# A change to a kernel

A Trainium2 kernel in raw Bass. Each change is traced through the code before it is run; then its result is given, and at the end why.

## The inputs

From the reference program:

~~~python
D_MODEL = 1024
BATCH = 1
SEQ = 256
DEPTH = 2
A_WIDTH = D_MODEL // 2
A_HEAD_DIM = 128
A_HEADS = A_WIDTH // A_HEAD_DIM
A_CHUNK = 64
B_WIDTH = D_MODEL - A_WIDTH
B_HEAD_DIM = 64
B_HEADS = B_WIDTH // B_HEAD_DIM
B_CONFIGS = ((128, 1), (512, 4), (2048, 16))
EVEN_IN = 5 * A_WIDTH + 3 * B_WIDTH
C_HEADS = 8
C_HEAD_DIM = D_MODEL // C_HEADS // 2
C_Q_BLOCK = 128
ODD_IN = 3 * D_MODEL
D_FF = 2816
N_EXPERTS = 8
TOP_K = 2
ROPE_THETA = 10000.0
LN_EPS = 1e-5
RMS_EPS = 1e-5
MASK_VALUE = -1e30
MIN_FORGET = 1e-30
DEEPNORM_ALPHA = (2 * DEPTH) ** 0.25
DEEPNORM_BETA = (8 * DEPTH) ** -0.25
N_EVEN = (DEPTH + 1) // 2
N_ODD = DEPTH // 2
F32 = jnp.float32
kernel_name = 'hybrid_hgrn2_dilated_diffattn_moe_encoder'
_drawn_inputs = setup_inputs
def setup_inputs(seed: int = 0) -> dict:
    key = jax.random.key(seed)
    keys = iter(jax.random.split(key, 32))
    D = D_MODEL
    beta = DEEPNORM_BETA
    def normal(shape, scale):
        return jax.random.normal(next(keys), shape, F32) * scale
    def gain(shape):
        return 1.0 + normal(shape, 0.02)
    even_cols = jnp.concatenate([jnp.ones((3 * A_WIDTH,), F32), jnp.full((A_WIDTH,), beta, F32),
                                 jnp.ones((A_WIDTH + 2 * B_WIDTH,), F32), jnp.full((B_WIDTH,), beta, F32)])
    odd_cols = jnp.concatenate([jnp.ones((2 * D,), F32), jnp.full((D,), beta, F32)])
    return {
        'x': normal((BATCH, SEQ, D), 1.0),
        'ev_w_in': normal((N_EVEN, D, EVEN_IN), D ** -0.5) * even_cols,
        'ev_lb_logits': normal((N_EVEN, A_WIDTH), 0.5),
        'ev_hgrn_norm': gain((N_EVEN, A_HEAD_DIM)),
        'ev_w_out': normal((N_EVEN, D, D), beta * D ** -0.5),
        'ev_ln1_g': gain((N_EVEN, D)),
        'ev_ln1_b': normal((N_EVEN, D), 0.02),
        'ev_w1': normal((N_EVEN, D, D_FF), beta * D ** -0.5),
        'ev_w3': normal((N_EVEN, D, D_FF), beta * D ** -0.5),
        'ev_w2': normal((N_EVEN, D_FF, D), beta * D_FF ** -0.5),
        'ev_ln2_g': gain((N_EVEN, D)),
        'ev_ln2_b': normal((N_EVEN, D), 0.02),
        'od_w_in': normal((N_ODD, D, ODD_IN), D ** -0.5) * odd_cols,
        'od_lambda': normal((N_ODD, 4, C_HEAD_DIM), 0.1),
        'od_subln': gain((N_ODD, 2 * C_HEAD_DIM)),
        'od_w_out': normal((N_ODD, D, D), beta * D ** -0.5),
        'od_ln1_g': gain((N_ODD, D)),
        'od_ln1_b': normal((N_ODD, D), 0.02),
        'od_router': normal((N_ODD, D, N_EXPERTS), D ** -0.5),
        'od_w1': normal((N_ODD, N_EXPERTS, D, D_FF), beta * D ** -0.5),
        'od_w3': normal((N_ODD, N_EXPERTS, D, D_FF), beta * D ** -0.5),
        'od_w2': normal((N_ODD, N_EXPERTS, D_FF, D), beta * D_FF ** -0.5),
        'od_ln2_g': gain((N_ODD, D)),
        'od_ln2_b': normal((N_ODD, D), 0.02),
    }
def setup_inputs(seed=0):
    import zlib
    import numpy as np
    out = dict(_drawn_inputs(seed))
    spreads = {}
    factors = {'ev_hgrn_norm': 8.0,
     'ev_ln2_g': 2.701,
     'od_lambda': 8.0,
     'od_subln': 37.427,
     'od_ln1_g': 7.564,
     'od_ln1_b': 16.445,
     'od_ln2_g': 22.649,
     'od_ln2_b': 23.264,
     'ev_ln2_b': 2.831}
    for name, (base, spread) in spreads.items():
        noise = np.random.default_rng([zlib.crc32(name.encode()), seed]).standard_normal(out[name].shape)
        drawn = base * np.exp(spread * noise) if base else spread * noise
        out[name] = __import__('jax').numpy.asarray(drawn.astype(out[name].dtype))
    for name, factor in factors.items():
        out[name] = (out[name] * factor).astype(out[name].dtype)
    return out
~~~

## The kernel

This version passes the check below. Parts that the changes do not touch are left out, as marked.

~~~python
import math
from contextlib import ExitStack
import numpy as np
import concourse.bass as bass
from concourse import mybir
ALU = mybir.AluOpType
ACT = mybir.ActivationFunctionType
AX_X = mybir.AxisListType.X
F32 = mybir.dt.float32
F32R = mybir.dt.float32r
U8 = mybir.dt.uint8
I32 = mybir.dt.int32
P = 128
S, D = 256, 1024
NT = S // P
KD = D // P
# ... lines 17 to 21 left out
NE = 8
# ... lines 23 to 32 left out
NB = 512
UB = 6
TILE = 3 * NB
NH = FF - (UB - 1) * NB
GT = 4
RAW = 2 * GT
G_SQ = [(2, NB)] * GT
THIRDS = ((0, 3), (3, 3), (6, 2))
UP_END = (6, 12, 18, 24, 30, 33)
# ... lines 42 to 66 left out
def constants():
# ... lines 68 to 80 left out
    before = np.broadcast_to((e[None, :] < e[:, None]).astype(np.float32).reshape(1, -1), (P, NE * NE))
# ... lines 82 to 88 left out
def trunk(nc, a, c, out):
    with ExitStack() as ctx:
        sem = lambda name: ctx.enter_context(nc.semaphore(name))
# ... lines 92 to 106 left out
        whi = [own(f"whi{i}", [P, TILE], F32R) for i in range(GT)]
        wlo = [own(f"wlo{i}", [P, TILE], F32R) for i in range(GT)]
        x = own("x", [P, NT, D])
        xT_at = cur[0]
        xT_hi = own("xT_hi", [P, KD, S], F32R)
        xT_lo = own("xT_lo", [P, KD, S], F32R)
        small = own("small", [P, 3, P])
        ident, earlier, slots = small[:, 0, :], small[:, 1, :], small[:, 2, :]
        rope = own("rope", [P, NT, 2, BD // 2])
        stat = own("stat", [P, NT, 2, 6])
        mv = own("mv", [P, NT, 2])
        ln_rs = own("ln_rs", [P, NT])
        neg_half = own("neg_half", [P, 8])
        router = own("router", [P, KD, NE])
        before = own("before", [P, NE, NE])
# ... lines 122 to 174 left out
        xn, m2 = at("xn", [P, NT, D], F32, after_gains)
# ... lines 176 to 181 left out
        pick, m9 = at("pick", [P, NT, P], F32, m8)
# ... lines 183 to 185 left out
        xT_f, m14 = at("xT_f", [P, KD, S], F32, m5)
        route, m16 = at("route", [P, 12, NT, NE], F32, m13)
        cmp, m17 = at("cmp", [P, 2, NT, NE, NE], F32, m16)
        ones, m19 = at("ones", [P, P], F32, m17)
        seat, m20 = at("seat", [P, NT, 2 * NE], F32, m19)
# ... lines 191 to 202 left out
        psum = ctx.enter_context(nc.psum_tensor("psum", [P, 8, 512], F32))
        raw_full = [sem(f"raw_full{i}") for i in range(RAW)]
        late_full = sem("late_full")
        hi_done, lo_done, tile_used = sem("hi_done"), sem("lo_done"), sem("tile_used")
        const_in, small_in, band_in, lb_in = sem("const_in"), sem("small_in"), sem("band_in"), sem("lb_in")
        x_in = [sem(f"x_in{t}") for t in range(NT)]
        lev_in, vec_in, gain_in, rope_in = (sem(n) for n in ("lev_in", "vec_in", "gain_in", "rope_in"))
        dve_link, pool_link = sem("dve_link"), sem("pool_link")
        t_ps, t_hi, t_lo = sem("t_ps"), sem("t_hi"), sem("t_lo")
        in_act, in_dve = sem("in_act"), sem("in_dve")
        ln_mv, ln_rstd = sem("ln_mv"), sem("ln_rstd")
        ln_done0, ln_done1, mix_done = sem("ln_done0"), sem("ln_done1"), sem("mix_done")
        up_silu, up_h = sem("up_silu"), sem("up_h")
        ht_ps, ht_hi, ht_lo = sem("ht_ps"), sem("ht_hi"), sem("ht_lo")
        g_sig, g_k, g_f, g_ln, g_hi, g_lo, g_lev = (sem(n) for n in ("g_sig", "g_k", "g_f", "g_ln", "g_hi", "g_lo", "g_lev"))
        gate_c = sem("gate_c")
        lb_e, lb_d = sem("lb_e"), sem("lb_d")
        rope_done = sem("rope_done")
        bt_ps, bt_act, bt_dve, bq_ps, bq_move = (sem(n) for n in ("bt_ps", "bt_act", "bt_dve", "bq_ps", "bq_move"))
        b_s, b_nm, b_p, b_n, b_tp, b_te, b_av = (sem(n) for n in ("b_s", "b_nm", "b_p", "b_n", "b_tp", "b_te", "b_av"))
        ht2_ps, ht2_act, ht2_dve = sem("ht2_ps"), sem("ht2_act"), sem("ht2_dve")
        e_ps, e_exp, e_qk, s_ps, s_copy, s_mask, o_ps = (sem(n) for n in ("e_ps", "e_exp", "e_qk", "s_ps", "s_copy", "s_mask", "o_ps"))
        r_sq, r_ms, r_rs = (sem(n) for n in ("r_sq", "r_ms", "r_rs"))
        rope2_pool = sem("rope2_pool")
# ... lines 227 to 234 stand in the diff
        rows_in, y_sent, back_in0, back_in1, back_used = (sem(n) for n in ("rows_in", "y_sent", "back_in0", "back_in1", "back_used"))
        m_silu, m_h, m_tp, m_thi, m_tlo, m_yhi, m_ylo, m_sc, m_acc = (
            sem(n) for n in ("m_silu", "m_h", "m_tp", "m_thi", "m_tlo", "m_yhi", "m_ylo", "m_sc", "m_acc"))
        on_kept, heads_out = sem("on_kept"), sem("heads_out")
        ones_set, sub_in, lm_in, lam_s, vec_zero = (sem(n) for n in ("ones_set", "sub_in", "lm_in", "lam_s", "vec_zero"))
        rows_done, out_sent = sem("rows_done"), sem("out_sent")
        def turned_at(i):
            return 4 * i if i < 2 else 4 * i - 2
# ... lines 243 to 255 left out
        def by_bank(xT, b):
            return xT[:, 4 * (b % 2):4 * (b % 2) + 4, (b // 2) * P:(b // 2 + 1) * P]
        def rawv(par, j, kc, n):
            return raw[GT * par + j][:, 0:kc * n].rearrange("p (k n) -> p k n", n=n)
        def load_group(sp, q, par, shapes, srcs, first=False):
# ... lines 261 to 264 left out
        def split_hi(act, q, par, shapes, js=range(GT), first=False, into=whi, since=1, twice=0):
            for j in js:
                kc, n = shapes[j]
                act.wait_ge(raw_full[GT * par + j], 16 * (q + 1) + 16 * twice * loads_twice(GT * par + j))
                if not first:
                    act.wait_ge(tile_used, 2 * GT * q + GT * (par - since) + j + 1)
                nc.scalar.copy(into[j][:, 0:kc * n], raw[GT * par + j][:, 0:kc * n]).then_inc(hi_done, 1)
        def split_lo(dve, q, par, shapes, js=range(GT), high=whi, into=wlo):
            for j in js:
                kc, n = shapes[j]
                dve.wait_ge(hi_done, 2 * GT * q + GT * par + j + 1)
                nc.vector.tensor_tensor(into[j][:, 0:kc * n], raw[GT * par + j][:, 0:kc * n],
                                        high[j][:, 0:kc * n].bitcast(F32), ALU.subtract).then_inc(lo_done, 1)
# ... lines 278 to 284 left out
        def high_part(act, q0, m, i, from_late=False, behind_late=False, into=None, free=GT):
            if from_late:
                act.wait_ge(late_full, 16 * len(IN_LATE))
            else:
                act.wait_ge(raw_full[i % RAW], landed(q0, m, i) - (16 if behind_late and i % RAW in [l % RAW for l in IN_LATE] else 0))
            if free:
                act.wait_ge(tile_used, RAW * q0 + i + 1 - free)
            n = N_ROWS[i % N_FF] * NB
            src = late[i] if from_late else raw[i % RAW]
            nc.scalar.copy((whi if into is None else into)[i % GT][:, 0:n], src[:, 0:n]).then_inc(hi_done, 1)
        def low_part(dve, q0, i, from_late=False, high=None, into=None):
            dve.wait_ge(hi_done, RAW * q0 + i + 1)
            n = N_ROWS[i % N_FF] * NB
            src = late[i] if from_late else raw[i % RAW]
            nc.vector.tensor_tensor((wlo if into is None else into)[i % GT][:, 0:n], src[:, 0:n],
                                    (whi if high is None else high)[i % GT][:, 0:n].bitcast(F32), ALU.subtract).then_inc(lo_done, 1)
        def ff_products(pe, q0, i, rows):
            pe.wait_ge(lo_done, RAW * q0 + i + 1)
            w_h, w_l = tile_row(whi[i % GT], i), tile_row(wlo[i % GT], i)
# ... lines 304 to 310 left out
        def group_used(q, par):
            return 2 * GT * q + GT * (par + 1)
        def tile_products(pe, q, par, j, kc, n, k0, lhs, outs, first_k, last_k):
            pe.wait_ge(lo_done, 2 * GT * q + GT * par + j + 1)
            hi, lo = lhs
            for kk in range(kc):
                k = k0 + kk
                w_h = whi[j][:, kk * n:(kk + 1) * n]
                w_l = wlo[j][:, kk * n:(kk + 1) * n]
# ... lines 320 to 324 left out
        Q_IN, Q_OUT, Q_UP, Q_DN, Q_IN2, Q_OUT2, Q_MOE = 0, 4, 5, 9, 11, 14, 15
# ... lines 326 to 360 left out
        TURNS = [(0, 4, 6, 1), (4, 4, 7, 2), (8, 4, 6, 3), (12, 4, 7, 4), (16, 4, 6, 5), (20, 2, 3, None)]
# ... lines 362 to 379 left out
        def q_moe(n):
            return Q_MOE + 6 * n
# ... lines 382 to 424 left out
        def _(pool):
            n_link = [0]
            def link(ins):
                n_link[0] += 1
                ins.then_inc(pool_link, 1)
                pool.wait_ge(pool_link, n_link[0])
# ... lines 431 to 443 left out
            def rotate(src, t, tmp, done):
                n = src.shape[1] // 32
                both = src.rearrange("p (n c) -> p n c", c=32)
# ... lines 447 to 491 left out
            pool.dma_start(sent[P:NE * P, :].rearrange("(r p) d -> p r d", p=P),
                           rows[:, None, :].broadcast_to([P, NE - 1, D])).then_inc(zero_out, 16)
# ... lines 494 to 509 left out
            nc.gpsimd.tensor_tensor(sq2, on2, on2, ALU.mult).then_inc(h_sq, 1)
            for g in range(3):
                pool.wait_ge(h_ms, g + 1)
                rsqrt(*(group_stat(v, g).rearrange("p t h -> p (t h)") for v in (hrs, hms)), 1.0 / AD).then_inc(h_pw, 1)
            ln_rsqrt(2)
            pool.wait_ge(ln_done1, 3)
            nc.gpsimd.memset(ones[:], 1.0).then_inc(ones_set, 1)
# ... lines 517 to 523 stand in the diff
                                        xn[:, i % NT, :], None).then_inc(sent_out, 16)
            pool.wait_ge(sent_out, 32 * NT)
            def load_rows(e):
                if e > 1:
                    pool.wait_ge(m_ga, 2 * e)
# ... lines 529 to 536 left out
            pool.wait_ge(m_ga, 2 * NE)
            for i in range(2 * NT):
                if i >= 2:
                    pool.wait_ge(back_used, i - 1)
                pool.indirect_dma_start(y_out[:] if i % 2 else rows[:], None, done_rows,
                                        bass.IndirectOffsetOnAxis(ap=row_from[:, i:i + 1], axis=0)).then_inc(back_in1 if i % 2 else back_in0, 16)
            ln_rsqrt(3)
        @block.scalar
        def _(act):
            def transposed_hi(i, bs=range(4)):
# ... lines 547 to 554 stand in the diff
                nc.scalar.copy(dst[:, 0, bass.ds(col, NB)], psum[:, 2 * par, :]).then_inc(in_act, 1)
                if to_end:
                    split_hi(act, *nxt, G_SQ, js=LATE, twice=twice)
            def even_block(b):
                q, par = Q_IN + b // 2, b % 2
                nxt = (q, 1) if par == 0 else (q + 1, 0)
                in_block(q, par, proj, b * NB, nxt, to_end=b < 7)
# ... lines 562 to 653 left out
            for b in range(UB):
                first = UP_END[b - 1] if b else 0
# ... lines 656 to 701 left out
            def move_maps(h):
# ... lines 703 to 705 left out
                nc.scalar.copy(aT[h % 2][:].rearrange("p s t -> p (s t)"), psum[:, 4 + h % 2, :]).then_inc(c_te, 1)
            map_exps(0)
            map_exps(1)
            for h in range(CH):
# ... lines 710 to 712 left out
                if h == 3:
                    act.wait_ge(c_av, 4)
                    nc.scalar.copy(on2, psum[:, 6:8, :].rearrange("p t (h c) -> p t h c", h=4)).then_inc(on_kept, 1)
# ... lines 716 to 718 left out
            for t in range(NT):
                act.wait_ge(t_ps, turned_at(4) + t + 1)
                nc.scalar.copy(by_bank(xT_hi, 2 * t), psum[:, 4 + t, :].rearrange("p (k s) -> p k s", s=P)).then_inc(t_hi, 1)
            act.wait_ge(c_av, 8)
            act.wait_ge(h_ms, 1)
            nc.scalar.activation(sq2[:, :, 0:2], psum[:, 3, :].rearrange("p (t h c) -> p t h c", t=NT, h=2), ACT.Square).then_inc(r_sq, 1)
            def mixed_hi(g):
                act.wait_ge(t_ps, turned_at(4) + 2 + g)
                nc.scalar.copy(turned_heads(xT_hi, g), psum[:, 3 + g, :]).then_inc(t_hi, 1)
            mixed_hi(1)
# ... lines 729 to 740 stand in the diff
                for b in range(2):
                    act.wait_ge(m_ga, 2 * n + b + 1)
                    nc.scalar.copy(xe_hi[:, 4 * b:4 * b + 4, :].rearrange("p k s -> p (k s)"), psum[:, 4 + b, :]).then_inc(m_ga_hi, 1)
            def keep_map(n):
                act.wait_ge(m_gt, n - NE + 2)
                nc.scalar.copy(put[:], psum[:, 7, 2 * P:4 * P]).then_inc(m_put_r, 1)
                nc.scalar.copy(slot_gate[:], psum[:, 7, 0:1]).then_inc(m_put_r, 1)
            def turn_hi(n, g):
                k0, kc, bank, _ = TURNS[g]
                act.wait_ge(m_tp, 6 * n + g + 1)
                nc.scalar.copy(hTe_hi[:, k0:k0 + kc, :].rearrange("p k s -> p (k s)"), psum[:, bank, 0:kc * P]).then_inc(m_thi, 1)
# ... lines 752 to 755 left out
            def block_e(n, b, tile0=0, last=False, again=False):
                end = tile0 + UP_END[b]
                high_parts(n, range((tile0 + UP_END[b - 1] if b else tile0) + GT, end + GT - 1), last, again)
                act.wait_ge(tile_used, RAW * q_moe(n) + end)
                act.wait_ge(m_h, UB * n + tile0 // N_FF * UB + b + 1)
# ... lines 761 to 763 left out
            def expert(n, last, again=False):
# ... lines 765 to 773 left out
                for half, first, end in ((0, N_UP + GT, HALF0_END), (1, HALF0_END + GT - 1, N_FF)):
                    high_parts(n, range(first, end + GT - 1), last, again)
                    act.wait_ge(tile_used, RAW * q_moe(n) + end)
# ... lines 777 to 780 left out
                    else:
                        act.wait_ge(y_sent, 16 * (n + 1))
                        nc.scalar.copy(y_out[:, cols], psum[:, 2 * half, :]).then_inc(m_yhi, 1)
                if not last:
                    high_parts(n, [N_FF + GT - 1], last, again)
# ... lines 786 to 792 stand in the diff
            expert(NE - 1, True)
            act.wait_ge(more_set, 1)
            flag = act.value_load(more[0:1, 0:1], min_val=0, max_val=1)
            with act.If(flag):
                with act.Fori(NE, 2 * NE) as n:
# ... lines 798 to 803 left out
        def _(dve):
            n_link = [0]
            def link(ins):
                n_link[0] += 1
                ins.then_inc(dve_link, 1)
                dve.wait_ge(dve_link, n_link[0])
            def transposed_lo(i, bs=range(4)):
                for b in bs:
                    dve.wait_ge(t_hi, moved_at(i) + b + 1)
                    nc.vector.tensor_tensor(by_bank(xT_lo, b), psum[:, 4 + b, :].rearrange("p (k s) -> p k s", s=P),
                                            by_bank(xT_hi, b).bitcast(F32), ALU.subtract).then_inc(t_lo, 1)
            def residual(bank, half, t):
                v = x[:, t, half * NB:(half + 1) * NB]
                link(nc.vector.scalar_tensor_tensor(v, v, ALPHA, psum[:, bank + t, :], ALU.mult, ALU.add))
# ... lines 818 to 828 stand in the diff
            def end_and_begin(i, q, bank, rest=None):
                dve.wait_ge(rows_done, i + 1)
                residual(bank, 1, 0)
                mean_var(0)
                normalize(i, 0)
                dve.wait_ge(tile_used, group_used(q, 1))
                residual(bank, 1, 1)
                mean_var(1)
                transposed_lo(i + 2, (0, 1))
                normalize(i, 1)
# ... lines 839 to 859 stand in the diff
                nc.vector.tensor_copy(dst[:, 1, bass.ds(col, NB)], psum[:, 2 * par + 1, :]).then_inc(in_dve, 1)
                if to_end:
                    split_lo(dve, *nxt, G_SQ, js=LATE)
            def even_block(b):
                q, par = Q_IN + b // 2, b % 2
                in_block(q, par, proj, b * NB, (q, 1) if par == 0 else (q + 1, 0), to_end=b < 7)
            sBv = sB[:].rearrange("p t (d c) -> p (t d) c", d=2)
            sAv = sA[:].rearrange("p t (d c) -> p (t d) c", d=2)
            lb = lbs[:, 0:1, :].broadcast_to([P, 4, 512])
            one_lb = lbs[:, 1:2, :].broadcast_to([P, 4, 512])
# ... lines 870 to 875 left out
            nc.vector.tensor_tensor(lbs[:, 0, :], lbs[:, 0, :], lbs[:, 0, :], ALU.subtract).then_inc(lb_d, 1)
# ... lines 877 to 884 left out
            nc.vector.tensor_tensor(sBv, sBv, one_lb, ALU.mult).then_inc(g_k, 1)
# ... lines 886 to 1010 left out
            for b in range(UB):
                first = UP_END[b - 1] if b else 0
# ... lines 1013 to 1093 left out
            def mixed_lo(g):
                dve.wait_ge(t_hi, moved_at(4) + 2 + g)
                nc.vector.tensor_tensor(turned_heads(xT_lo, g), psum[:, 3 + g, :], turned_heads(xT_hi, g).bitcast(F32),
                                        ALU.subtract).then_inc(t_lo, 1)
# ... lines 1098 to 1113 left out
            for t in range(NT):
                dve.wait_ge(t_hi, moved_at(4) + t + 1)
                nc.vector.tensor_tensor(by_bank(xT_lo, 2 * t), psum[:, 4 + t, :].rearrange("p (k s) -> p k s", s=P),
                                        by_bank(xT_hi, 2 * t).bitcast(F32), ALU.subtract).then_inc(t_lo, 1)
            mean_squares(2)
            normal_heads(1)
            mixed_lo(1)
            normal_heads(2)
            mixed_lo(2)
            split_lo(dve, Q_OUT2, 1, G_SQ)
# ... lines 1124 to 1165 stand in the diff
                                            xe_hi[:, dst, :].rearrange("p k s -> p (k s)").bitcast(F32),
                                            ALU.subtract).then_inc(m_ga_lo, 1)
            def turn_lo(n, g):
                k0, kc, bank, _ = TURNS[g]
                dve.wait_ge(m_thi, 6 * n + g + 1)
                nc.vector.tensor_tensor(hTe_lo[:, k0:k0 + kc, :].rearrange("p k s -> p (k s)"), psum[:, bank, 0:kc * P],
                                        hTe_hi[:, k0:k0 + kc, :].rearrange("p k s -> p (k s)").bitcast(F32),
                                        ALU.subtract).then_inc(m_tlo, 1)
            def low_parts(n, tiles, last=False, end=False):
                for i in tiles:
                    if i < N_FF or not last:
                        low_part(dve, q_moe(n), i, from_late=end and i in IN_LATE)
            def block_e(n, b, tile0=0, last=False, end=False):
# ... lines 1179 to 1182 left out
                nc.vector.tensor_tensor(h_e[:, b * NB:b * NB + w], silu_e[:, b % 2, 0:w], src, ALU.mult).then_inc(m_h, 1)
                low_parts(n, [stop + GT - 1], last, end)
            def add_half(n, half):
                cols = slice(half * NB, (half + 1) * NB)
                dve.wait_ge(m_sc, 2 * (n - NE + 1) + half + 1)
                nc.vector.tensor_tensor(x[:, :, cols], x[:, :, cols], psum[:, 4 + 2 * half:6 + 2 * half, :],
                                        ALU.add).then_inc(m_acc, 1)
            def statistics(half):
                dve.wait_ge(m_acc, 2 + half)
# ... lines 1192 to 1202 left out
            def expert(n, e, last, end=False):
# ... lines 1204 to 1214 left out
                for half, first, stop in ((0, N_UP + GT, HALF0_END), (1, HALF0_END + GT - 1, N_FF)):
# ... lines 1216 to 1223 left out
                    if last:
                        cols = slice(half * NB, (half + 1) * NB)
                        dve.wait_ge(m_yhi, 2 * n + half + 1)
                        nc.vector.scalar_tensor_tensor(y_lo[:, cols], psum[:, 2 * half, :], slot_gate[:],
                                                       y_hi[:, cols].bitcast(F32), ALU.mult, ALU.subtract).then_inc(m_ylo, 1)
                if last:
                    add_half(n, 1)
# ... lines 1231 to 1247 stand in the diff
            link(nc.vector.tensor_tensor(flat(ROW), flat(ROW), flat(POS), ALU.add))
            link(nc.vector.tensor_tensor(route[:, ROW], route[:, ROW], route[:, EB, 0:1, :].broadcast_to([P, NT, NE]), ALU.add))
            def by_rank(plane, i):
                for r in range(2):
                    ins = nc.vector.scalar_tensor_tensor(flat(R0 + r), flat(GTR), float(r), flat(plane), ALU.is_equal, ALU.mult)
                link(ins)
                link(nc.vector.tensor_reduce(disp[:, i, :], route[:, R0:R0 + 2].rearrange("p r t e -> p (r t) e"), AX_X, ALU.add))
            by_rank(ROW, 0)
            nc.vector.tensor_scalar(row_from[:], disp[:, 0, :], float(ZERO_ROW), None, ALU.min)
            nc.vector.tensor_copy(row_to[:], disp[:, 0, :]).then_inc(m_idx, 1)
# ... lines 1258 to 1264 stand in the diff
            link(nc.vector.tensor_tensor(route[:, GATE], route[:, EXS], route[:, TOP, :, 2:3].broadcast_to([P, NT, NE]), ALU.mult))
            by_rank(GATE, 1)
            with dve.Fori(0, NE - 1) as n:
                expert(n, n, False)
            expert(NE - 1, NE - 1, True, end=True)
            statistics(1)
            flag = dve.value_load(more[0:1, 0:1], min_val=0, max_val=1)
            with dve.If(flag):
# ... lines 1273 to 1279 left out
                dve.wait_ge(m_acc, 2 * NE + 3)
# ... lines 1281 to 1289 left out
        def _(pe):
            def transpose_chunks(src, ts=range(NT), norm=None, mixed=None):
                for t in ts:
                    if mixed is not None:
                        pe.wait_ge(mix_done, mixed + t + 1)
                    if norm is not None:
                        pe.wait_ge(ln_done1 if t else ln_done0, norm + 1)
                    for kb in range(2):
                        for kk in range(4):
                            ins = nc.tensor.transpose(psum[:, 4 + 2 * t + kb, kk * P:(kk + 1) * P], src(4 * kb + kk, t), ident)
                        ins.then_inc(t_ps, 1)
            def last_group(q, shapes, k0s, lhs, bank, last_k, high=whi, low=wlo):
                hi, lo = lhs
                for t in range(NT):
                    for j, (kc, n) in enumerate(shapes):
                        if t == 0:
                            pe.wait_ge(lo_done, 2 * GT * q + GT + j + 1)
                        for kk in range(kc):
                            k = k0s[j] + kk
                            w_h = high[j][:, kk * n:(kk + 1) * n]
                            w_l = low[j][:, kk * n:(kk + 1) * n]
# ... lines 1311 to 1314 left out
                        if t == NT - 1:
                            ins.then_inc(tile_used, 1)
                    if t == 0:
                        ins.then_inc(rows_done, 1)
            def x_chunk(k, t):
                return x[:, t, k * P:(k + 1) * P]
            def begin_stage(i, q, shapes, k0s, outs):
                transpose_chunks(x_chunk, ts=(0,), norm=i)
                for t in range(NT):
                    for j in range(GT):
                        if t == 0:
                            pe.wait_ge(lo_done, 2 * GT * q + j + 1)
                        kc, n = shapes[j]
                        pe.wait_ge(t_lo, moved_at(i + 2) + 2 * t + 1 + (k0s[j] + kc - 1) // 4)
                        for kk in range(kc):
                            k = k0s[j] + kk
                            w_h, w_l = (w[j][:, kk * n:(kk + 1) * n] for w in (whi, wlo))
                            ps = outs(j, t)
                            nc.tensor.matmul(ps, xT_hi[:, k, t * P:(t + 1) * P], w_h, start=(k == 0), stop=False)
                            nc.tensor.matmul(ps, xT_hi[:, k, t * P:(t + 1) * P], w_l, start=False, stop=False)
                            ins = nc.tensor.matmul(ps, xT_lo[:, k, t * P:(t + 1) * P], w_h, start=False, stop=(k == KD - 1))
                        if t == NT - 1:
                            ins.then_inc(tile_used, 1)
# ... lines 1338 to 1354 stand in the diff
                    if i == 2:
                        pe.wait_ge(ht2_dve if hp else ht2_act, 1)
                    for hh in range(2):
                        for t in range(NT):
                            h = 2 * hp + hh
                            src = proj[:, t, h * AD:(h + 1) * AD] if i == 0 else sB[:, t, (i - 1) * 512 + h * AD:(i - 1) * 512 + (h + 1) * AD]
                            ins = nc.tensor.transpose(psum[:, 4 + 2 * i % 4 + hp, hh * S + t * P:hh * S + t * P + P], src, ident)
# ... lines 1362 to 1415 left out
            def scores(n):
# ... lines 1417 to 1422 left out
                for hh in range(2):
                    for i in range(2):
                        dst = psum[:, 4 + n % 2, hh * S + i * P:hh * S + i * P + P]
                        ts, tt = (i, 1 - i) if li == 0 else (i, i)
# ... lines 1427 to 1511 left out
            def ff_rows(i):
# ... lines 1513 to 1516 left out
                bank = 4 * (i // 6 % 2) + 2 * (i // 3 % 2) if i < UP_END[-2] else 6
# ... lines 1518 to 1608 left out
            for t in range(NT):
# ... lines 1610 to 1612 left out
                ins.then_inc(t_ps, 1)
            def turn_heads(g):
                pe.wait_ge(mix_done, 2 + 2 * g)
                for kk in range(2):
                    k = 2 + 2 * g + kk
                    for t in range(NT):
                        ins = nc.tensor.transpose(psum[:, 3 + g, kk * S + t * P:kk * S + t * P + P], proj2[:, t, k * P:(k + 1) * P], ident)
                ins.then_inc(t_ps, 1)
            for j in range(GT):
                if j != 1:
                    pe.wait_ge(t_lo, moved_at(4) + (2 if j == 0 else j + 1))
                tile_products(pe, Q_OUT2, 0, j, 2, NB, 2 * j, (xT_hi, xT_lo),
                              [(psum[:, t, :], t * P) for t in range(NT)], 0, KD - 1)
# ... lines 1626 to 1658 stand in the diff
                    for t in range(NT):
                        ins = nc.tensor.matmul(psum[:, 4 + k // 4, (k % 4) * P:(k % 4 + 1) * P],
                                               xn[:, t, k * P:(k + 1) * P], pick[:, t, :], start=(t == 0), stop=(t == NT - 1))
                    if k % 4 == 3:
                        ins.then_inc(m_ga, 1)
            def turn_rows(n):
                pe.wait_ge(rows_in, 16 * n)
                for k in range(KD):
                    ins = nc.tensor.transpose(psum[:, 4 + k // 4, (k % 4) * P:(k % 4 + 1) * P], rows[:, k * P:(k + 1) * P], ident)
                    if k % 4 == 3:
                        ins.then_inc(m_ga, 1)
            def place(picks):
                pe.wait_ge(m_pick, picks)
# ... lines 1672 to 1677 left out
            def turn_hidden_e(n, g):
                k0, kc, bank, _ = TURNS[g]
# ... lines 1680 to 1690 left out
            def up_rows(i):
                k0, kc = UP_ROWS[i]
                bank = 2 * (i // 6 % 2) + (i // 3 % 2 if i < UP_END[-2] else 0)
# ... lines 1694 to 1705 left out
            def expert(n, last, end=False):
                for b in range(1, UB):
# ... lines 1708 to 1712 left out
                    if b in TURN_AFTER:
                        g = TURN_AFTER[b]
                        pe.wait_ge(m_h, UB * n + b + 2)
# ... lines 1716 to 1720 left out
                for i in range(N_UP, N_FF):
# ... lines 1722 to 1726 left out
                    ff_products(pe, q_moe(n), i, down_rows(i))
                    if i == N_UP + 1:
                        pe.wait_ge(m_h, UB * n + UB + 2)
                        turn_hidden_e(n, 5)
                if last:
                    scatter(n, 1)
                else:
# ... lines 1734 to 1741 stand in the diff
                expert(n, False)
            expert(NE - 1, True, end=True)
            flag = pe.value_load(more[0:1, 0:1], min_val=0, max_val=1)
            with pe.If(flag):
                with pe.Fori(NE, 2 * NE) as n:
                    pe.wait_ge(m_acc, 2 * n - 2 * NE + 3)
                    gather(n - NE + 3)
# ... lines 1749 to 1758 left out
    arrays, ins, consts = {}, {}, {}
# ... lines 1760 to 1762 left out
        ins[name] = nc.dram_tensor(f"in_{name}", v.shape, mybir.dt.from_np(v.dtype), kind="ExternalInput").ap()
# ... lines 1764 to 1769 left out
~~~

## The check

Each version is built for the chip and then run in the instruction-level simulator with its race detector on. The run must end, and the outputs must be finite and agree with the reference within bounds. A version can fail by a data race, a semaphore race, a deadlock, NaN or inf, wrong values, a read of memory that it has not written, or a refusal by the build. The simulator fills memory that was never written with NaN and refuses most reads of bytes that still belong to an earlier tile.

## Change 1, to the kernel above

~~~diff
--- before.py
+++ after.py
@@ -227,8 +227,9 @@
         h_sq, h_ms, h_pw = sem("h_sq"), sem("h_ms"), sem("h_pw")
         lam_x = sem("lam_x")
         c_s, c_mx, c_e, c_a, c_tp, c_te, c_av = (sem(n) for n in ("c_s", "c_mx", "c_e", "c_a", "c_tp", "c_te", "c_av"))
-        rt_in, bf_in, rx_act, rx_dve, m_lg, m_sel, m_ex, m_d, m_pos, more_set, xn_set = (
-            sem(n) for n in ("rt_in", "bf_in", "rx_act", "rx_dve", "m_lg", "m_sel", "m_ex", "m_d", "m_pos", "more_set", "xn_set"))
+        rt_in, bf_in, rx_act, m_lg, m_sel, m_ex, m_d, m_pos, more_set, xn_set = (
+            sem(n) for n in ("rt_in", "bf_in", "rx_act", "m_lg", "m_sel", "m_ex", "m_d", "m_pos", "more_set", "xn_set"))
+        m_pick0 = sem("m_pick0")
         m_pick, m_ga, m_ga_hi, m_ga_lo, m_put_r, m_gt, m_tot, x_scaled = (
             sem(n) for n in ("m_pick", "m_ga", "m_ga_hi", "m_ga_lo", "m_put_r", "m_gt", "m_tot", "x_scaled"))
         zero_set, zero_out, m_idx, sent_out = (sem(n) for n in ("zero_set", "zero_out", "m_idx", "sent_out"))
@@ -517,7 +518,7 @@
             load_gains(3, "od_ln2_g", "od_ln2_b")
             pool.wait_ge(zero_out, 16)
             pool.wait_ge(y_sent, 16)
-            pool.wait_ge(xn_set, 1)
+            pool.wait_ge(xn_set, NT)
             pool.wait_ge(m_idx, 1)
             for i in range(2 * NT):
                 pool.indirect_dma_start(sent, bass.IndirectOffsetOnAxis(ap=row_to[:, i:i + 1], axis=0),
@@ -547,8 +548,10 @@
                 for b in bs:
                     act.wait_ge(t_ps, turned_at(i) + b + 1)
                     nc.scalar.copy(by_bank(xT_hi, b), psum[:, 4 + b, :].rearrange("p (k s) -> p k s", s=P)).then_inc(t_hi, 1)
-            transposed_hi(0)
-            split_hi(act, Q_IN, 0, G_SQ, first=True)
+            transposed_hi(0, (0, 1))
+            split_hi(act, Q_IN, 0, G_SQ, js=(0,), first=True)
+            transposed_hi(0, (2, 3))
+            split_hi(act, Q_IN, 0, G_SQ, js=(1, 2, 3), first=True)
             def in_block(q, par, dst, col, nxt, to_end=True, twice=0):
                 split_hi(act, *nxt, G_SQ, js=EARLY, twice=twice)
                 act.wait_ge(tile_used, group_used(q, par))
@@ -729,12 +732,15 @@
             split_hi(act, Q_OUT2, 1, G_SQ, js=(0,), twice=1)
             mixed_hi(2)
             split_hi(act, Q_OUT2, 1, G_SQ, js=(1, 2, 3), twice=1)
-            for i in range(GT):
+            for i in range(GT - 1):
                 high_part(act, q_moe(0), 1, i)
-            for b in range(3):
-                act.wait_ge(t_ps, turned_at(5) + b + 1)
-                nc.scalar.copy(by_bank(xT_f, b), psum[:, 4 + b, :].rearrange("p (k s) -> p k s", s=P)).then_inc(rx_act, 1)
-            nc.scalar.copy(xn[:], x[:]).then_inc(xn_set, 1)
+            for t in range(NT):
+                for b in (2 * t, 2 * t + 1):
+                    act.wait_ge(t_ps, turned_at(5) + b + 1)
+                    nc.scalar.copy(by_bank(xT_f, b), psum[:, 4 + b, :].rearrange("p (k s) -> p k s", s=P)).then_inc(rx_act, 1)
+                if t == 0:
+                    high_part(act, q_moe(0), 1, GT - 1)
+                nc.scalar.copy(xn[:, t, :], x[:, t, :]).then_inc(xn_set, 1)
             act.wait_ge(m_d, 1)
             nc.scalar.activation(route[:, 4], route[:, 3], ACT.Exp).then_inc(m_ex, 1)
             def gather_hi(n):
@@ -786,7 +792,7 @@
                     block_e(n, 0, tile0=N_FF)
             gather_hi(0)
             block_e(0, 0)
-            act.wait_ge(xn_set, 1)
+            act.wait_ge(xn_set, NT)
             nc.scalar.activation(x[:], x[:], ACT.Copy, scale=ALPHA).then_inc(x_scaled, 1)
             with act.Fori(0, NE - 1) as n:
                 expert(n, False)
@@ -818,11 +824,13 @@
                 link(nc.vector.bn_stats(stat[:, t, half, :], v))
             def mean_var(t):
                 nc.vector.bn_aggr(mv[:, t, :], stat[:, t, :, :].rearrange("p a b -> p (a b)")).then_inc(ln_mv, 1)
-            def normalize(i, t):
+            def normalize(i, t, between=None):
                 v = x[:, t, :]
                 dve.wait_ge(gain_in, 32 * (i + 1))
                 dve.wait_ge(ln_mv, NT * i + t + 1)
                 link(nc.vector.scalar_tensor_tensor(v, v, mv[:, t, 0:1], gains[:, 0, :], ALU.subtract, ALU.mult))
+                if between:
+                    between()
                 dve.wait_ge(ln_rstd, NT * i + t + 1)
                 nc.vector.scalar_tensor_tensor(v, v, ln_rs[:, t:t + 1], gains[:, 1, :], ALU.mult,
                                                ALU.add).then_inc(ln_done1 if t else ln_done0, 1)
@@ -839,21 +847,13 @@
                 if rest:
                     split_lo(dve, *rest, js=LATE)
                 transposed_lo(i + 2, (2, 3))
-            def end_of_stage(i, q, bank, q_next):
-                for t in range(NT):
-                    if t == 0:
-                        dve.wait_ge(rows_done, i + 1)
-                    else:
-                        dve.wait_ge(tile_used, group_used(q, 1))
-                    residual(bank, 1, t)
-                    mean_var(t)
-                    normalize(i, t)
-                low_part(dve, q_next, 0)
             def sum_squares(r, sq):
                 dve.wait_ge(r_sq, r + 1)
                 nc.vector.tensor_reduce(vec[:, 32:40].rearrange("p (t h) -> p t h", h=4), sq, AX_X, ALU.add).then_inc(r_ms, 1)
-            transposed_lo(0)
-            split_lo(dve, Q_IN, 0, G_SQ)
+            transposed_lo(0, (0, 1))
+            split_lo(dve, Q_IN, 0, G_SQ, js=(0,))
+            transposed_lo(0, (2, 3))
+            split_lo(dve, Q_IN, 0, G_SQ, js=(1, 2, 3))
             def in_block(q, par, dst, col, nxt, to_end=True):
                 split_lo(dve, *nxt, G_SQ, js=EARLY)
                 dve.wait_ge(tile_used, group_used(q, par))
@@ -1124,42 +1124,52 @@
             dve.wait_ge(tile_used, group_used(Q_OUT2, 0))
             for t in range(NT):
                 residual(0, 0, t)
-            end_of_stage(2, Q_OUT2, 2, q_moe(0))
             LG, GTR, TOP, DIF, EXS, SEL, GATE, POS = range(8)
-            dve.wait_ge(t_ps, turned_at(6))
-            nc.vector.tensor_copy(by_bank(xT_f, 3), psum[:, 7, :].rearrange("p (k s) -> p k s", s=P)).then_inc(rx_dve, 1)
-            dve.wait_ge(m_lg, 1)
-            link(nc.vector.tensor_copy(route[:, LG], psum[:, 0, 0:NT * NE].rearrange("p (t e) -> p t e", e=NE)))
-            dve.wait_ge(bf_in, 16)
-            both = lambda i: cmp[:, i].rearrange("p t a b -> p (t a b)")
-            other = route[:, LG, :, None, :].broadcast_to([P, NT, NE, NE])
-            mine = route[:, LG, :, :, None].broadcast_to([P, NT, NE, NE])
-            nc.vector.tensor_tensor(cmp[:, 0], other, mine, ALU.is_gt)
-            link(nc.vector.tensor_tensor(cmp[:, 1], other, mine, ALU.is_equal))
-            link(nc.vector.tensor_tensor(cmp[:, 1], cmp[:, 1], before[:, None, :, :].broadcast_to([P, NT, NE, NE]), ALU.mult))
-            link(nc.vector.tensor_tensor(both(0), both(0), both(1), ALU.add))
             flat = lambda i: route[:, i].rearrange("p t e -> p (t e)")
-            link(nc.vector.tensor_reduce(flat(GTR), cmp[:, 0].rearrange("p t a b -> p (t a) b"), AX_X, ALU.add))
-            nc.vector.tensor_scalar(flat(SEL), flat(GTR), 2.0, None, ALU.is_lt).then_inc(m_sel, 1)
-            link(nc.vector.tensor_reduce(route[:, TOP, :, 0], route[:, LG], AX_X, ALU.max))
-            nc.vector.tensor_tensor(route[:, DIF], route[:, LG], route[:, TOP, :, 0:1].broadcast_to([P, NT, NE]),
-                                    ALU.subtract).then_inc(m_d, 1)
-            dve.wait_ge(small_in, 16)
-            dve.wait_ge(m_pos, 1)
-            link(nc.vector.tensor_scalar(flat(POS), psum[:, 1, 0:NT * NE], 1.0, None, ALU.add))
-            link(nc.vector.tensor_tensor(flat(POS), flat(POS), flat(SEL), ALU.mult))
+            def compare(t):
+                dve.wait_ge(m_lg, t + 1)
+                link(nc.vector.tensor_copy(route[:, LG, t, :], psum[:, 3 * t, 0:NE]))
+                lg = route[:, LG, t, :]
+                other, mine = lg[:, None, :].broadcast_to([P, NE, NE]), lg[:, :, None].broadcast_to([P, NE, NE])
+                nc.vector.tensor_tensor(cmp[:, 0, t], other, mine, ALU.is_gt)
+                link(nc.vector.tensor_tensor(cmp[:, 1, t], other, mine, ALU.is_equal))
+            def select(t):
+                dve.wait_ge(bf_in, 16)
+                link(nc.vector.tensor_tensor(cmp[:, 1, t], cmp[:, 1, t], before[:], ALU.mult))
+                link(nc.vector.tensor_tensor(cmp[:, 0, t], cmp[:, 0, t], cmp[:, 1, t], ALU.add))
+                link(nc.vector.tensor_reduce(route[:, GTR, t, :], cmp[:, 0, t], AX_X, ALU.add))
+                nc.vector.tensor_scalar(route[:, SEL, t, :], route[:, GTR, t, :], 2.0, None, ALU.is_lt).then_inc(m_sel, 1)
+            def seat_first(t):
+                dve.wait_ge(small_in, 16)
+                dve.wait_ge(m_pos, t + 1)
+                link(nc.vector.tensor_scalar(route[:, POS, t, :], psum[:, 1 - t, NE:2 * NE], 1.0, None, ALU.add))
+                link(nc.vector.tensor_tensor(route[:, POS, t, :], route[:, POS, t, :], route[:, SEL, t, :], ALU.mult))
+                link(nc.vector.tensor_scalar(seat[:, t, 0:NE], route[:, POS, t, :], -1.0, None, ALU.add))
+                nc.vector.tensor_scalar(pick[:, t, :], slots, seat[:, t, 0:1], None, ALU.is_equal).then_inc(m_pick if t else m_pick0, 1)
+            dve.wait_ge(rows_done, 3)
+            residual(2, 1, 0)
+            mean_var(0)
+            normalize(2, 0)
+            dve.wait_ge(tile_used, group_used(Q_OUT2, 1))
+            residual(2, 1, 1)
+            mean_var(1)
+            normalize(2, 1, between=lambda: compare(0))
+            select(0)
+            seat_first(0)
+            nc.vector.memset(mv[:, 0, :], 0.0).then_inc(m_h, 1)
+            nc.vector.memset(mv[:, 1, :], 0.0).then_inc(m_h, 1)
+            nc.vector.memset(stat[:], 0.0).then_inc(m_acc, 1)
+            compare(1)
+            select(1)
+            seat_first(1)
             def seats(r):
                 link(nc.vector.tensor_scalar(seat[:, :, r * NE:(r + 1) * NE], route[:, POS], -1.0 - r * P, None, ALU.add))
-            seats(0)
             def pick_tokens(n, e):
                 for t in range(NT):
-                    ins = nc.vector.tensor_scalar(pick[:, t, :], slots, seat[:, t, bass.ds(n, 1)], None, ALU.is_equal)
-                if e is None:
-                    ins.then_inc(m_pick, 1)
-                    return
+                    nc.vector.tensor_scalar(pick[:, t, :], slots, seat[:, t, bass.ds(n, 1)], None, ALU.is_equal)
                 nc.vector.tensor_copy(gate_col[:], route[:, GATE, :, bass.ds(e, 1)].rearrange("p t e -> p (t e)")).then_inc(m_pick, 1)
-            def gather_lo(n):
-                for b in range(2):
+            def gather_lo(n, bs=range(2)):
+                for b in bs:
                     dve.wait_ge(m_ga_hi, 2 * n + b + 1)
                     dst = slice(4 * b, 4 * b + 4)
                     nc.vector.tensor_tensor(xe_lo[:, dst, :].rearrange("p k s -> p (k s)"), psum[:, 4 + b, :],
@@ -1231,17 +1241,18 @@
                 else:
                     low_parts(n, [N_FF + GT - 1])
                     block_e(n, 0, tile0=N_FF)
-            pick_tokens(0, None)
+            low_part(dve, q_moe(0), 0)
             dve.wait_ge(m_tot, 1)
             link(nc.vector.tensor_reduce(route[:, TOP, 0, 3:4], psum[:, 2, 0:NE], AX_X, ALU.max))
             nc.vector.tensor_scalar(more[:], route[:, TOP, 0, 3:4], float(P), None, ALU.is_gt).then_inc(more_set, 1)
-            nc.vector.memset(mv[:, 0, :], 0.0).then_inc(m_h, 1)
-            nc.vector.memset(mv[:, 1, :], 0.0).then_inc(m_h, 1)
-            nc.vector.memset(stat[:], 0.0).then_inc(m_acc, 1)
+            gather_lo(0, (0,))
             low_part(dve, q_moe(0), 1)
-            gather_lo(0)
+            gather_lo(0, (1,))
             low_part(dve, q_moe(0), 2)
             low_part(dve, q_moe(0), 3)
+            link(nc.vector.tensor_reduce(route[:, TOP, :, 0], route[:, LG], AX_X, ALU.max))
+            nc.vector.tensor_tensor(route[:, DIF], route[:, LG], route[:, TOP, :, 0:1].broadcast_to([P, NT, NE]),
+                                    ALU.subtract).then_inc(m_d, 1)
             ROW, R0, EB = 8, 9, 11
             nc.vector.tensor_scalar(route[:, EB, 0, :], slots[:, 0:NE], float(P), -1.0, ALU.mult, ALU.add)
             link(nc.vector.tensor_scalar(flat(ROW), flat(POS), float(P), float((NE - 1) * P), ALU.is_gt, ALU.mult))
@@ -1258,7 +1269,7 @@
             block_e(0, 0)
             seats(1)
             dve.wait_ge(m_ex, 1)
-            dve.wait_ge(m_sel, 1)
+            dve.wait_ge(m_sel, NT)
             link(nc.vector.tensor_tensor(route[:, EXS], route[:, EXS], route[:, SEL], ALU.mult))
             link(nc.vector.tensor_reduce(route[:, TOP, :, 1], route[:, EXS], AX_X, ALU.add))
             link(nc.vector.reciprocal(route[:, TOP, :, 2], route[:, TOP, :, 1]))
@@ -1338,17 +1349,27 @@
                         if t == 0 and j == TURN_AT:
                             transpose_chunks(x_chunk, ts=(1,), norm=i)
             TURN_AT = 2
-            def square_block(q, par, bank, turned=None):
-                for j in range(GT):
-                    if turned is not None and 2 * j in (0, 4):
-                        pe.wait_ge(t_lo, turned - 1 + j // 2)
+            def square_block(q, par, bank, first=0):
+                for j in range(first, GT):
                     tile_products(pe, q, par, j, 2, NB, 2 * j, (xT_hi, xT_lo),
                                   [(psum[:, bank + t, :], t * P) for t in range(NT)], 0, KD - 1)
+            def first_tile():
+                pe.wait_ge(lo_done, 1)
+                for t in range(NT):
+                    pe.wait_ge(t_lo, 2 * t + 1)
+                    for k in range(2):
+                        w_h, w_l = (w[0][:, k * NB:(k + 1) * NB] for w in (whi, wlo))
+                        nc.tensor.matmul(psum[:, t, :], xT_hi[:, k, t * P:(t + 1) * P], w_h, start=(k == 0), stop=False)
+                        nc.tensor.matmul(psum[:, t, :], xT_hi[:, k, t * P:(t + 1) * P], w_l, start=False, stop=False)
+                        ins = nc.tensor.matmul(psum[:, t, :], xT_lo[:, k, t * P:(t + 1) * P], w_h, start=False, stop=False)
+                ins.then_inc(tile_used, 1)
+                pe.wait_ge(t_lo, 4)
             pe.wait_ge(const_in, 16)
             for t in range(NT):
                 pe.wait_ge(x_in[t], 16)
                 transpose_chunks(x_chunk, ts=(t,))
-            square_block(Q_IN, 0, 0, turned=4)
+            first_tile()
+            square_block(Q_IN, 0, 0, first=1)
             square_block(Q_IN, 1, 2)
             def queries_keys_hgrn(i):
                 for hp in range(2):
@@ -1626,33 +1647,49 @@
                 if j in (1, 2):
                     turn_heads(j)
             last_group(Q_OUT2, G_SQ, [2 * j for j in range(GT)], (xT_hi, xT_lo), 2, KD - 1)
-            def keep_busy(n, bank):
+            SEL = 5
+            def keep_busy(n):
                 for _ in range(n):
-                    nc.tensor.matmul(psum[:, bank, 0:S], ident, x[:, 0, 0:S], start=True, stop=True)
+                    nc.tensor.matmul(psum[:, 2, 0:S], ident, x[:, 0, 0:S], start=True, stop=True)
+            def router_products(t):
+                for k in range(KD):
+                    if k % 4 == 0:
+                        pe.wait_ge(rx_act, 2 * t + k // 4 + 1)
+                    ins = nc.tensor.matmul(psum[:, 3 * t, 0:NE], xT_f[:, k, t * P:(t + 1) * P], router[:, k, :],
+                                           start=(k == 0), stop=(k == KD - 1))
+                ins.then_inc(m_lg, 1)
+            def gather_half(t, ks):
+                for k in ks:
+                    ins = nc.tensor.matmul(psum[:, 4 + k // 4, (k % 4) * P:(k % 4 + 1) * P],
+                                           xn[:, t, k * P:(k + 1) * P], pick[:, t, :], start=False, stop=(t == NT - 1 and k % 4 == 3))
+                return ins
             pe.wait_ge(rt_in, 16)
-            for t in range(NT):
-                transpose_chunks(x_chunk, ts=(t,), norm=2)
-                keep_busy(2, 2 + t)
-                pe.wait_ge(rx_act, 2 + t)
-                if t:
-                    pe.wait_ge(rx_dve, 1)
-                for k in range(KD):
-                    ins = nc.tensor.matmul(psum[:, 0, t * NE:(t + 1) * NE], xT_f[:, k, t * P:(t + 1) * P], router[:, k, :],
-                                           start=(k == 0), stop=(k == KD - 1))
-                if t:
-                    ins.then_inc(m_lg, 1)
-                keep_busy(4 if t else 1, 2 + t)
-            SEL = 5
-            pe.wait_ge(m_sel, 1)
+            transpose_chunks(x_chunk, ts=(0,), norm=2)
+            keep_busy(2)
+            router_products(0)
+            for b in range(2):
+                nc.tensor.matmul(psum[:, 4 + b, :], earlier[:, 0:1].broadcast_to([P, P]), ident[:, None, :].broadcast_to([P, 4, P]),
+                                 start=True, stop=False)
+            transpose_chunks(x_chunk, ts=(1,), norm=2)
             pe.wait_ge(small_in, 16)
             pe.wait_ge(ones_set, 1)
-            nc.tensor.matmul(psum[:, 1, 0:NE], earlier, route[:, SEL, 0, :], start=True, stop=True)
-            nc.tensor.matmul(psum[:, 1, NE:2 * NE], ones[:], route[:, SEL, 0, :], start=True, stop=False)
-            nc.tensor.matmul(psum[:, 1, NE:2 * NE], earlier, route[:, SEL, 1, :], start=False, stop=True).then_inc(m_pos, 1)
+            pe.wait_ge(m_sel, 1)
+            nc.tensor.matmul(psum[:, 1, NE:2 * NE], earlier, route[:, SEL, 0, :], start=True, stop=True).then_inc(m_pos, 1)
+            nc.tensor.matmul(psum[:, 0, NE:2 * NE], ones[:], route[:, SEL, 0, :], start=True, stop=False)
+            router_products(1)
+            pe.wait_ge(xn_set, 1)
+            pe.wait_ge(m_pick0, 1)
+            gather_half(0, range(0, 4))
+            pe.wait_ge(m_sel, 2)
+            nc.tensor.matmul(psum[:, 0, NE:2 * NE], earlier, route[:, SEL, 1, :], start=False, stop=True).then_inc(m_pos, 1)
+            gather_half(0, range(4, KD))
+            pe.wait_ge(xn_set, NT)
+            pe.wait_ge(m_pick, 1)
+            gather_half(1, range(0, 4)).then_inc(m_ga, 1)
             for t in range(NT):
                 ins = nc.tensor.matmul(psum[:, 2, 0:NE], ones[:], route[:, SEL, t, :], start=(t == 0), stop=(t == NT - 1))
             ins.then_inc(m_tot, 1)
-            keep_busy(2, 3)
+            gather_half(1, range(4, KD)).then_inc(m_ga, 1)
             def gather(picks):
                 pe.wait_ge(m_pick, picks)
                 for k in range(KD):
@@ -1734,8 +1771,6 @@
                     pe.wait_ge(m_yhi, 2 * n + 1)
                     first_block(n + 1)
                     pe.wait_ge(m_yhi, 2 * n + 2)
-            pe.wait_ge(xn_set, 1)
-            gather(1)
             pe.wait_ge(more_set, 1)
             first_block(0)
             with pe.Fori(0, NE - 1) as n:
~~~

### Trace

1. Hunks in order.
   - Semaphores: `rx_dve` is dropped and `m_pick0` is added.
   - Pool: the wait becomes `xn_set >= NT` before the indirect scatter.
   - ACT start: `transposed_hi(0)` and `split_hi(Q_IN, 0)` are interleaved as banks 4,5, tile 0, banks 6,7, tiles 1-3.
   - ACT router part: `high_part` 3 moves, all four `xT_f` copies are on ACT, and `xn` is copied per `t`.
   - ACT later: `xn_set >= NT` before the scaling of `x`.
   - DVE: `normalize` gains `between`; `end_of_stage` is removed; the low splits are interleaved.
   - DVE routing: done per `t` as `compare`, `select`, `seat_first`, using PSUM banks 0, 1 and 3, `cmp`, `route`, `seat`, `pick`.
   - DVE after routing: `low_part` 0, `m_tot`, `gather_lo(0, (0,))`, and the maximum/`DIF` pair with `m_d` moved behind the gather. `m_sel` wait becomes NT.
   - PE start: `first_tile` replaces tile 0 of the first `square_block`.
   - PE router: per-`t` products into banks 0 and 3, a zeroing matmul into banks 4 and 5, `gather_half` in four pieces. `gather(1)` is removed.

2. First block. Can tile 0 run before `xT` is ready? `first_tile` waits `lo_done >= 1`, then `t_lo >= 1` at t=0 and `t_lo >= 3` at t=1. `by_bank(b)` covers chunks 4(b%2) to 4(b%2)+3 of token tile b//2, so chunks 0 and 1 need banks b=0 and b=2, which are counts 1 and 3. DVE now issues `transposed_lo(0, (0, 1))`, `split_lo` of tile 0, then b=2,3. ACT has the same order and needs only `t_ps` and `raw_full`. The wait `t_lo >= 4` precedes the other tiles. One `tile_used` increment comes from `first_tile` and three from `first=1`, four as before. This closes.

3. The `xT_f` copies. `by_bank(xT_f, b)` for b=0,1 follows `t_ps >= turned_at(5)+1` and `+2`, and gives `rx_act` 1 and 2; b=2,3 gives 3 and 4. `router_products(t)` waits `2 * t + k // 4 + 1`, so 1, 2, 3, 4. No printed line still needs `rx_dve`. The moved `high_part` for i=3 keeps its ACT position after i=2 and still waits on `tile_used` 120 (8*15+3+1-4), which the end of `last_group` for Q_OUT2 supplies (8*14+8=120). This closes.

4. PSUM banks 0, 1, 3. Bank 0 columns 0:8 hold the t=0 logits. DVE copies them in `compare(0)` after `m_lg >= 1`. PE's `start=True` into bank 0 columns 8:16 follows `m_sel >= 1`, which comes from `select(0)` after that copy. Bank 3 takes the t=1 logits after `transpose_chunks(ts=(1,), norm=2)`, hence after `ln_done1` and after `residual(2, 1, 1)` read bank 3. `seat_first(0)` reads bank 1 and `seat_first(1)` reads bank 0, after `m_pos` 1 and 2. The t=1 position is the ones-sum of SEL 0 plus the earlier-sum of SEL 1, as before. Nothing writes bank 0 between `start=True` and the accumulating matmul. This closes.

5. Can `between` stall `normalize(2, 1)`? `compare(0)` waits `m_lg >= 1`. PE needs `ln_done0` 3, already given by `normalize(2, 0)`, and `rx_act` 2 from ACT, which waits only on `t_ps` and earlier tiles. Pool's `ln_rstd` for t=1 needs `mean_var(1)`, issued before. PE's wait for `ln_done1` comes after `router_products(0)`. No cycle here.

6. The zeroing of banks 4 and 5. `earlier` is the stationary matrix that counts preceding tokens. If it is strictly triangular as its use implies, column 0 is zero, and the product writes zeros and sets the written bits over all 512 columns. The Trainium skill's PSUM page says a matmul without `first_mm` adds where the bit is set, so every later `start=False` slice adds onto zero. ACT's reads of banks 4 and 5 are over, since `router_products(0)` waited `rx_act` 1 and 2.
   A suspicion remains: is `earlier` loaded? PE's `wait_ge(small_in, 16)` now stands after these two matmuls, while `const_in` was waited at the start. The DMAs that feed `small` are left out, so whether `const_in` or another chain covers that plane is not decided here. It stays a possible data race.

7. Gather counts. `m_pick0` goes to 1 at t=0 and `m_pick` to 1 at t=1; PE waits each before the matching `pick` plane, and `xn_set` 1 and NT before the matching `xn` plane. `m_ga` becomes 1 after bank 4 and 2 after bank 5, as `gather_hi(0)` expects. `m_tot` sits between them in bank 2, which `keep_busy` used earlier on the same engine. This closes.

8. `m_d` moved; what waits on it, and where? On DVE the new order after `seat_first(1)` is `low_part(dve, q_moe(0), 0)`, the wait `m_tot >= 1`, `more_set`, `gather_lo(0, (0,))`, `low_part` 1, `gather_lo(0, (1,))`, `low_part` 2 and 3, and only then the subtraction with `.then_inc(m_d, 1)`.
   - `gather_lo(0, (0,))` begins with `dve.wait_ge(m_ga_hi, 2 * n + b + 1)`, so `m_ga_hi >= 1`.
   - `m_ga_hi` is incremented in ACT's `gather_hi`, by the copies of banks 4 and 5 into `xe_hi`.
   - On ACT, right after the `xn` loop, the unchanged lines are `act.wait_ge(m_d, 1)` and the `ACT.Exp` with `.then_inc(m_ex, 1)`. `def gather_hi(n):` follows them, and the call `gather_hi(0)` stands further down, just before `block_e(0, 0)`.

9. Could something else release either side? The old `m_d` increment, in the removed block before `m_pos`, is gone, and the moved one is the only increment printed. ACT therefore stops at `m_d >= 1` with value 0. DVE stops at `m_ga_hi >= 1` with value 0, because ACT has not reached `gather_hi(0)`. The call cannot precede its definition, and that definition is below the wait in the same ACT stream. The values do not depend on data: n=0, b=0 gives the target 1, and no earlier gather exists. The Trainium skill's architecture page says each engine has its own instruction stream and synchronizes through semaphores, so a blocked stream does not run past its wait. Cycle: ACT waits for DVE's `m_d`, DVE waits for ACT's `m_ga_hi`.

10. Do the rest of the engines get there? PE delivers both `m_ga` counts and `m_tot` with no need of `m_d`, then waits `more_set >= 1`, which DVE sets before its stop. PE's first block soon needs splits and gathered halves that never come. Pool waits on `m_idx`, set by DVE later still. Nothing outside the cycle breaks it.

11. Weighing: the circular wait of step 8 is met on every schedule once routing ends. The `earlier` read of step 6 would come earlier in time but depends on left-out loads. Other counts close. The forecast is a hang at the first gather, with ACT at `m_d` and DVE at `m_ga_hi`.

Verdict before the run: it deadlocks (chance of passing: 3 in 100).

### Result

The version deadlocked.

~~~text
DeadlockException: Deadlock detected!
simulate(): machine quiescent with 20 timeline(s) still parked — deadlock:
  core 0 I-1499: parked on SemWait { wait: SyncWait { sync_type: semaphore, id: 208, ant_name: Some("m_idx"), wait_mode: sem_ge_imm, wait_value: Some(1), wait_reg: None }, receive_overhead_ns: 8 }
  core 0 I-2301: parked on SemWait { wait: SyncWait { sync_type: semaphore, id: 193, ant_name: Some("m_d"), wait_mode: sem_ge_imm, wait_value: Some(1), wait_reg: None }, receive_overhead_ns: 8 }
  core 0 I-4255: parked on SemWait { wait: SyncWait { sync_type: semaphore, id: 200, ant_name: Some("m_ga_hi"), wait_mode: sem_ge_imm, wait_value: Some(1), wait_reg: None }, receive_overhead_ns: 7 }
[cut]
~~~

## Why change 1 failed

Another version passed the same check. Against the failing version:

~~~diff
--- before.py
+++ after.py
@@ -1161,6 +1161,9 @@
             nc.vector.memset(stat[:], 0.0).then_inc(m_acc, 1)
             compare(1)
             select(1)
+            link(nc.vector.tensor_reduce(route[:, TOP, :, 0], route[:, LG], AX_X, ALU.max))
+            nc.vector.tensor_tensor(route[:, DIF], route[:, LG], route[:, TOP, :, 0:1].broadcast_to([P, NT, NE]),
+                                    ALU.subtract).then_inc(m_d, 1)
             seat_first(1)
             def seats(r):
                 link(nc.vector.tensor_scalar(seat[:, :, r * NE:(r + 1) * NE], route[:, POS], -1.0 - r * P, None, ALU.add))
@@ -1250,9 +1253,6 @@
             gather_lo(0, (1,))
             low_part(dve, q_moe(0), 2)
             low_part(dve, q_moe(0), 3)
-            link(nc.vector.tensor_reduce(route[:, TOP, :, 0], route[:, LG], AX_X, ALU.max))
-            nc.vector.tensor_tensor(route[:, DIF], route[:, LG], route[:, TOP, :, 0:1].broadcast_to([P, NT, NE]),
-                                    ALU.subtract).then_inc(m_d, 1)
             ROW, R0, EB = 8, 9, 11
             nc.vector.tensor_scalar(route[:, EB, 0, :], slots[:, 0:NE], float(P), -1.0, ALU.mult, ALU.add)
             link(nc.vector.tensor_scalar(flat(ROW), flat(POS), float(P), float((NE - 1) * P), ALU.is_gt, ALU.mult))
~~~

The change moves the `DIF` subtraction with `.then_inc(m_d, 1)` behind `low_part(dve, q_moe(0), 3)`, hence behind `gather_lo(0, (0,))`.

`gather_lo` begins with `dve.wait_ge(m_ga_hi, 2 * n + b + 1)`; for n=0, b=0 that is 1. `m_ga_hi` rises only in ACT's `gather_hi`, called as `gather_hi(0)` below the `ACT.Exp`, which stands behind `act.wait_ge(m_d, 1)`. ACT therefore waits for DVE and DVE for ACT, both at 0. The message shows these waits: I-2301 on `m_d` and I-4255 on `m_ga_hi`. It names no engine, but the code places them on ACT and DVE. I-1499 on `m_idx` is likely Pool following, since DVE increments `m_idx` later.

In the original kernel the same ACT order was safe because `m_d` was incremented before `dve.wait_ge(m_pos, 1)`, well before `gather_lo(0)`.

The repair puts the reduce and subtraction between `select(1)` and `seat_first(1)`, after `compare(1)` has written the second half of `LG`, and removes the late copy. This cures the cycle.

The rule comes from the code's waits and the message. The Trainium skill's architecture page says the engines run independent instruction streams synchronized by semaphores, so a chip would hang too (not run).

The trace in hindsight. The forecast was right. Step 8 decided it, by setting DVE's `gather_lo(0, (0,))` before the only printed `m_d` increment and ACT's `act.wait_ge(m_d, 1)` before `gather_hi(0)`. Step 9 closed other releases, and step 10's `m_idx` wait matches I-1499. Recounted: `tile_used` 120 is 8*15+3+1-4, and the `m_ga_hi` target is 1. Step 6 rested on left-out loads and on `earlier` being triangular. The passing version keeps that read of `earlier` before `small_in` and passed the race detector, so the doubt raised no fault in the simulator; a chip is not run.

To carry over. When a semaphore increment is moved later on one engine, list every wait now in front of it and check that the engine waiting for that increment does not produce what those waits need further down its own stream.
